# A change to a kernel

A Trainium2 kernel in raw Bass. Each change is traced through the code before it is run; then its result is given, and at the end why.

## The inputs

From the reference program:

~~~python
D_MODEL = 1024
BATCH = 1
SEQ = 256
DEPTH = 2
N_MIXERS = 2
N_RG_LAYERS = (DEPTH + 1) // 2
N_NSA_LAYERS = DEPTH // 2
RMS_EPS = 1e-6
D_FF = 4 * D_MODEL
D_RNN = D_MODEL
RG_BLOCKS = 4
RG_BLOCK_W = D_RNN // RG_BLOCKS
CONV_W = 4
RG_C = 8.0
N_HEADS = 16
HEAD_DIM = D_MODEL // N_HEADS
N_KV_GROUPS = 4
HEADS_PER_GROUP = N_HEADS // N_KV_GROUPS
CMP_LEN = 32
CMP_STRIDE = 16
CMP_RATIO = CMP_LEN // CMP_STRIDE
SLC_LEN = 64
N_SELECT = 16
WINDOW = 512
Q_BLOCK = 128
Q_COLS = N_HEADS * HEAD_DIM
KV_COLS = N_KV_GROUPS * HEAD_DIM
GATE_COLS = 3 * N_HEADS
NSA_IN_COLS = Q_COLS + 6 * KV_COLS + GATE_COLS
ALIBI_MAX = 8.0
NEG_INF = -1e30
FORCE_BONUS = 1e4
CHUNK = 64
N_A = DEPTH // 2
N_B = DEPTH - N_A
ALPHA = (2.0 * DEPTH) ** 0.25
BETA = (8.0 * DEPTH) ** -0.25
A_HEAD_DIM = 64
A_HEADS = D_MODEL // A_HEAD_DIM
LORA_W = 64
LORA_A = 64
LORA_G = 128
GN_EPS = 64e-5
B_HEAD_DIM = 64
B_HEADS = D_MODEL // (2 * B_HEAD_DIM)
SUBLN_EPS = 1e-5
REL_BUCKETS = 32
REL_MAX_DIST = 128
def setup_inputs(seed=0):
    out = dict(first_inputs(seed))
    for name, value in second_inputs(seed + 1).items():
        if name != "x":
            out[name + "_2"] = value
    return out
def setup_inputs(seed=0):
    import zlib
    import numpy as np
    out = dict(_drawn_inputs(seed))
    spreads = {}
    factors = {'norm_mix': 4.052,
     'norm_final': 2.861,
     'rg_b_a': 8.0,
     'rg_b_x': 8.0,
     'nsa_b_gate': 51.377,
     'nsa_pe_k': 60.474,
     'nsa_pe_v': 39.862,
     'a_w1_2': 5.345,
     'a_w2_2': 5.247,
     'a_a0_2': 6.697,
     'a_lnx_g_2': 16.612,
     'a_lnx_b_2': 44.118,
     'b_lam_2': 3.976,
     'b_subln_g_2': 5.523,
     'norm_ffn': 3.864}
    for name, (base, spread) in spreads.items():
        noise = np.random.default_rng([zlib.crc32(name.encode()), seed]).standard_normal(out[name].shape)
        drawn = base * np.exp(spread * noise) if base else spread * noise
        out[name] = __import__('jax').numpy.asarray(drawn.astype(out[name].dtype))
    for name, factor in factors.items():
        out[name] = (out[name] * factor).astype(out[name].dtype)
    return out
~~~

## The kernel

This version passes the check below. Parts that the changes do not touch are left out, as marked.

~~~python
import math
from contextlib import ExitStack
import concourse.bass as bass
import numpy as np
from concourse import mybir
P = 128
D = 1024
T = 256
NC = D // P
FF = 4 * D
TILE = 4096
RING = 3
RMS_EPS = 1e-6
LN_EPS = 1e-5
GN_EPS = 64e-5
# ... lines 16 to 20 left out
DH = 64
CMP_LEN, CMP_STRIDE = 32, 16
NCMP = T // CMP_STRIDE - 1
CH = 64
NT = T // CH
# ... lines 26 to 29 left out
NORMS = 9
# ... lines 31 to 67 left out
TURN, BANK, USE = {}, [], []
def _turns(name, n, first=None):
    TURN[name] = len(BANK)
# ... lines 71 to 115 left out
for _n, _w in [("w_k", 4), ("w_h", 1), ("a_h", 1), ("g_h", 1), ("w_z", 4), ("a_z", 4), ("kk", 1), ("g_z", 4), ("kk_b", 4),
               ("w_r", 4), ("w_v", 4), ("bonus", 4), ("vt", 4), ("gram_b", 8), ("gram_l", 4), ("bt", 4),
               ("gram_k", 8), ("kt", 4)]:
# ... lines 119 to 122 left out
for _t in range(NT):
    _turns(("wkv", _t), 4 if _t < NT - 1 else 3)
for _n, _w in [("gn_m", 4), ("gn_v", 1), ("gn_b", 4)]:
# ... lines 126 to 128 left out
for _n, _w in [("da_v", 4), ("da_q", 4), ("da_k", 4), ("bias", 6)]:
# ... lines 130 to 149 left out
def build(nc, weights, params, consts, rows, heads, t5, x_in, out):
# ... lines 151 to 157 left out
    with ctx:
        def sb(name, shape, dt=f32):
            return ctx.enter_context(nc.sbuf_tensor(name, shape, dt))
# ... lines 161 to 163 left out
        work = sb("work", [P, 17, NC * T])
        x = sb("x", [P, 2, D])
# ... lines 166 to 169 left out
        nst = sb("nst", [P, 20 * 2 * NORMS])
        zeros = sb("zeros", [P, P], bf16)
        def over(name, i, shape):
            return nc.alloc_sbuf_tensor_at(name, shape, f32r, offset=work_at + 4 * NC * T * i)
        psum = ctx.enter_context(nc.psum_tensor("psum", [P, 8, 512], f32))
# ... lines 175 to 180 left out
        spread_at = (con_at + 4 * (T + 2 * 2 * 8 * NCMP + 2 - D)) // 32 * 32
        spread = nc.alloc_sbuf_tensor_at("spread", [16, D], f32, offset=spread_at)
# ... lines 183 to 210 left out
        SM_NLAM, SM_GSUB, SM_LAM, SM_BGATE, SM_SP = 560, 562, 564, 566, 568
        SM_HALF_A, SM_HALF_X = 624, 632
# ... lines 213 to 219 stand in the diff
        def units(i):
            return work[:, i, :].rearrange("p (c n t) -> p c n t", c=NC, n=NT)
        rw_y = units(RW_Y)
        rw_ar = work[:, 4:6, :].rearrange("p a f -> p (a f)").rearrange("p (c n a t) -> p c n a t", c=NC, n=NT, a=2)
        rw_gk = work[:, 2:4, :].rearrange("p a f -> p (a f)").rearrange("p (c n t) -> p c n t", c=NC, n=NT)
        rw_gb = work[:, 8:10, :].rearrange("p a f -> p (a f)").rearrange("p (c n t) -> p c n t", c=NC, n=NT)
        rw_s = work[:, RW_X, 0:512].rearrange("p (c i) -> p c i", c=NC)
        rw_g = work[:, RW_X, 512:1024].rearrange("p (c i) -> p c i", c=NC)
        rw_u = work[:, RW_X, 1024:1536].rearrange("p (c i) -> p c i", c=NC)
        head_rstd = small[0:16, 0:T]
# ... lines 230 to 240 left out
        sems = {}
        def sig(name):
# ... lines 243 to 248 stand in the diff
        params_in = sig("params_in")
        x_loaded = [sig(f"x_loaded{th}") for th in range(2)]
# ... lines 251 to 263 left out
        def bank(q, n=512):
            return psum[:, BANK[q], 0:n]
        def bank2(q, a=2):
            return psum[:, BANK[q], :].rearrange("p (a t) -> p a t", a=a)
# ... lines 268 to 271 left out
        def read_out(eng, q):
            eng.wait_ge(bank_taken[BANK[q]], USE[q] + 1)
# ... lines 274 to 288 left out
        class Count:
            def __init__(self, eng):
                self.eng, self.n, self.last = eng, {}, None
            def done(self, ins, name):
                self.n[name] = self.n.get(name, 0) + 1
                self.last = name
                ins.then_inc(sig(name), 1)
            def taken(self, ins, q):
                self.last = f"bank_taken{BANK[q]}"
                self.n[self.last] = USE[q] + 1
                ins.then_inc(bank_taken[BANK[q]], 1)
            def settle(self):
                self.eng.wait_ge(sig(self.last), self.n[self.last])
        block = ctx.enter_context(nc.Block())
        @block.sync
        def _(sp):
# ... lines 305 to 309 left out
            sp.dma_start(scales[:, 0, :], bass.AP(rows.tensor, 0, [[0, P], [1, D]])).then_inc(sig("first_row_in"), 16)
# ... lines 311 to 329 left out
        def _(pe):
            mm = nc.tensor.matmul
            def open_bank(q):
                if USE[q]:
                    pe.wait_ge(bank_taken[BANK[q]], USE[q])
            def idle(q, n):
                for _ in range(n):
                    mm(bank(q), zeros[:, :], view(zeros[:, 0:1], [[0, 512]]), start=True, stop=True)
# ... lines 338 to 703 left out
            def lora_up(q, w, at, n, out_rows, src, ready):
                pe.wait_ge(sig("mixed"), 4 * ready)
                open_bank(q)
                for k in range(NC):
                    last = mm(psum[out_rows, BANK[q], 0:T], w[:, at + k * n:at + k * n + n], src[:, k, :],
                              start=(k == 0), stop=(k == NC - 1))
                last.then_inc(bank_filled, 1)
            def lora_down(q0, w, at, rows, hid, hid_turn):
                read_out(pe, hid_turn)
                for m in range(NC):
# ... lines 714 to 716 left out
                    last = mm(bank2(q)[:, m % 2, :], w[rows, at + m * P:at + m * P + P], hid,
# ... lines 718 to 728 left out
            def head_rows(q, src, ready, counts):
                open_bank(q)
                for c in range(NC):
                    if c % 2 == 0:
                        pe.wait_ge(sig(ready), counts[c // 2])
                    last = mm(psum[0:16, BANK[q], 0:T], cst("head")[:, 14 - 2 * c:30 - 2 * c], src[:, c, :],
                              start=(c == 0), stop=(c == NC - 1))
                last.then_inc(bank_filled, 1)
            def head_spread(q0):
                for c in range(NC):
# ... lines 739 to 741 left out
                    last = mm(bank2(q)[:, c % 2, :], spread[:, c * P:c * P + P], head_rstd, start=True, stop=True)
                    if c % 2:
                        last.then_inc(bank_filled, 1)
            def per_unit(q, c0, fn, width):
                open_bank(q)
                for c in range(c0, c0 + 512 // (NT * width)):
                    for tc in range(NT):
                        for hf in range(2):
                            at = ((c - c0) * NT + tc) * width
                            lhsT, rhs = fn(half(hf), c, tc)
                            last = mm(psum[half(hf), BANK[q], at:at + width], lhsT, rhs, start=True, stop=True)
# ... lines 753 to 766 left out
            lora_down(TURN["w_z"], w, 2048, slice(0, 64), lora_h[0:64, 0, :], TURN["w_h"])
            lora_down(TURN["a_z"], w, 2048, slice(64, 128), lora_h[64:128, 0, :], TURN["a_h"])
# ... lines 769 to 775 stand in the diff
                    pe.wait_ge(sig("r_split"), k // 2 + 1)
            def v_in(k):
# ... lines 778 to 797 left out
            for i in range(4):
                per_unit(TURN["bt"] + i, 2 * i, swap(chunks(RW_B)), CH)
            for c in range(NC):
                per_unit(TURN["gram_k"] + c, c, lambda hf, c, tc: (
                    chunks(RW_K)[hf, c, tc * CH:tc * CH + CH],
                    rw_ar[hf, c, tc, :, :].rearrange("p a t -> p (a t)")), 2 * CH)
            for i in range(4):
                per_unit(TURN["kt"] + i, 2 * i, swap(chunks(RW_K)), CH)
            for l in range(1, LEVELS):
                pe.wait_ge(sig("inv_masked"), l)
                for i in range(4):
# ... lines 809 to 811 left out
                    else:
                        pe.wait_ge(sig("inv_first"), 2)
                    per_unit(TURN[("inv_t", l)] + i, 2 * i, lambda hf, c, tc: (
                        units(RW_LM)[hf, c, tc, :], units(RW_X)[hf, c, tc, :]), CH)
                for i in range(4):
                    read_out(pe, TURN[("inv_t", l)] + i)
                    if l < LEVELS - 1:
                        per_unit(TURN[("inv_xy", l)] + 2 * i, 2 * i, lambda hf, c, tc: (
                            rw_y[hf, c, tc, :], units(RW_T1)[hf, c, tc, :]), CH)
                        per_unit(TURN[("inv_xy", l)] + 2 * i + 1, 2 * i, lambda hf, c, tc: (
                            units(RW_T1)[hf, c, tc, :], rw_y[hf, c, tc, :]), CH)
                    else:
                        per_unit(TURN[("inv_xy", l)] + i, 2 * i, lambda hf, c, tc: (
                            units(RW_T1)[hf, c, tc, :], rw_y[hf, c, tc, :]), CH)
            for i in range(4):
                read_out(pe, TURN[("inv_xy", LEVELS - 1)] + i)
                read_out(pe, TURN["vt"] + i)
                read_out(pe, TURN["bt"] + i)
                read_out(pe, TURN["kt"] + i)
            for c in range(NC):
                read_out(pe, TURN["gram_k"] + c)
            for tc in range(NT):
                q = TURN[("wkv", tc)]
                def heads(q, terms, first=True, final=True):
                    if first:
                        open_bank(q)
                    for c in range(NC):
                        for i, term in enumerate(terms):
                            for hf in range(2):
                                lhsT, rhs = term(half(hf), c)
                                last = mm(psum[half(hf), BANK[q], c * CH:c * CH + CH], lhsT, rhs,
# ... lines 843 to 846 left out
                state, y = q + 2, q + 3 if tc < NT - 1 else q + 2
                heads(q, [lambda hf, c: (rw_gk[hf, c, tc, 0:CH], units(RW_VT)[hf, c, tc, :])], True, tc == 0)
                heads(y, [lambda hf, c: (units(RW_VT)[hf, c, tc, :], rw_gk[hf, c, tc, CH:2 * CH])], True, False)
# ... lines 850 to 855 left out
                if tc < NT - 1:
                    heads(state, [lambda hf, c: (units(RW_KT)[hf, c, tc, :], units(RW_VT)[hf, c, tc, :])], True, False)
                read_out(pe, q + 1)
                if tc < NT - 1:
                    heads(state, [lambda hf, c: (units(RW_BT)[hf, c, tc, :], rw_u[hf, c, :])], False, True)
                heads(y, [lambda hf, c: (rw_u[hf, c, :], rw_gb[hf, c, tc, CH:2 * CH])], False, True)
            read_out(pe, TURN[("wkv", NT - 1)] + 2)
            head_sums(TURN["gn_m"], buf(RW_YO))
            head_rows(TURN["gn_v"], chunks(RW_TMP2), "gn_sq", [1, 2, 3, 4])
            open_bank(TURN["gn_b"])
            idle(TURN["gn_b"], 8)
            pe.wait_ge(sig("gn_rstd"), 1)
# ... lines 868 to 881 left out
            for i in range(6):
                q = TURN["bias"] + i
# ... lines 884 to 932 left out
        def _(act):
# ... lines 934 to 936 left out
            def filled(q):
                act.wait_ge(bank_filled, q + 1)
# ... lines 939 to 949 left out
            def stat(i, th, at=0):
                at += 20 * (2 * i + th)
                return nst[:, at:at + 1]
            def square(i, th, n):
                if i:
                    read_out(act, ACC[i][(th, n)])
                else:
                    act.wait_ge(x_loaded[th], 16)
# ... lines 958 to 965 stand in the diff
                done(A(act_split[:, 4 * n:4 * n + 4, 0, P * th:P * th + P], bank2(q, 4), ACT.Copy), "acts_high")
            def norm(i, next_tile=None):
                def out(th):
                    for n in range(2):
                        if i == 4:
                            q = TR[4][(th, n)]
                            filled(q)
                            taken(A(chunks(RW_X8)[:, 4 * n:4 * n + 4, P * th:P * th + P], bank2(q, 4), ACT.Copy), q)
# ... lines 974 to 1005 left out
            def mlp(layer, next_tile):
# ... lines 1007 to 1010 left out
                def first_high(th):
                    q = TURN[("up", layer, 0)] + 1 + 2 * th
                    filled(q)
                    done(A(up_split[:, :, 0, P * th:P * th + P], bank2(q, 4), ACT.Copy), "first_high")
# ... lines 1015 to 1031 left out
                    elif next_tile:
                        split(next_tile)
            def values_high(dst, src, i, ready, name):
# ... lines 1035 to 1041 stand in the diff
            act.wait_ge(params_in, 16)
            act.wait_ge(sig("conv_padded"), 1)
            def conv_in(i):
                q = TURN[f"rg_x{i // 2}"] + i % 2
                filled(q)
                A(rg_xp[:, 2 * i:2 * i + 2, 3:3 + T], bank2(q), ACT.Copy)
                for m in range(2):
                    c = 2 * i + m
                    ins = A(chunks(RG_XC)[:, c, :], bank2(q)[:, m, :], ACT.Identity, scale=col("conv_w", 24 + c),
                            bias=col("conv_b", c))
# ... lines 1052 to 1061 left out
            taken(A(tv_rows[0:8, :], psum[0:8, BANK[q], 0:384], ACT.Copy), q)
# ... lines 1063 to 1070 left out
            def output_branch(i):
                q = TURN[("rg_y", i)]
                filled(q)
                taken(A(chunks(RG_Y)[:, 2 * i:2 * i + 2, :], bank2(q), ACT.Copy), q)
            def gates_in(i):
                for blk in (2 * i, 2 * i + 1):
                    for g, (dst, bias) in enumerate(((RG_R, "b_a"), (RG_I, "b_x"))):
                        q = TURN[("rg_gates", i)] + 2 * (blk % 2) + g
                        filled(q)
                        for m in range(2):
                            c = 2 * blk + m
                            ins = A(chunks(dst)[:, c, :], bank2(q)[:, m, :], ACT.Tanh, scale=0.5,
                                    bias=small[:, (SM_HALF_A if g == 0 else SM_HALF_X) + c:][:, 0:1])
                        taken(ins, q)
            def decay(i):
                a, x2, u = (buf(b)[:, 1024 * i:1024 * i + 1024] for b in (RG_A, RG_R, RG_U))
                act.wait_ge(sig("rg_rate"), i + 1)
                done(A(a, x2, ACT.Exp, scale=-1.0), "rg_decay")
# ... lines 1089 to 1099 left out
            for i in range(2):
                act.wait_ge(sig("rg_sq"), i + 1)
                u = buf(RG_U)[:, i * 1024:i * 1024 + 1024]
                done(A(u, u, ACT.Sqrt, scale=0.25), "rg_root")
# ... lines 1104 to 1108 left out
            taken(A(chunks(RG_Y)[:, 2:4, :], bank2(q), ACT.Gelu_apprx_tanh), q)
            values_high(xc_split, xc_raw, 0, "hy_raw", "hy_high")
            values_high(xc_split, xc_raw, 1, "hy_raw", "hy_high")
            for i in (2, 3):
                q = TURN[("rg_y", i)]
                filled(q)
                taken(A(chunks(RG_Y)[:, 2 * i:2 * i + 2, :], bank2(q), ACT.Gelu_apprx_tanh), q)
# ... lines 1116 to 1121 stand in the diff
            norm(2)
            split("nsa_c")
            w_gate = col("w_gate", 0, 8 * 48)
# ... lines 1125 to 1130 left out
            for kv in range(2):
                q = TURN["c_in"] + kv
                filled(q)
                taken(A(c_in[:, kv, :, :], bank2(q), ACT.Copy), q)
            q = TURN["lam"]
            filled(q)
            taken(A(small[:, SM_LAM:SM_LAM + 2], bank(q, 2), ACT.Exp, scale=float(D)), q)
            split("nsa_q1")
            def queries(i):
                q = TURN["q"] + i
                filled(q)
                taken(A(chunks(NSA_Q)[:, 2 * i:2 * i + 2, :], bank2(q), ACT.Copy, scale=DH ** -0.5), q)
# ... lines 1143 to 1150 left out
            taken(A(c_hid[:, 1, :], bank(q)[:, 32:32 + 2 * NCMP], ACT.Gelu_apprx_tanh), q)
            q = TURN["gate"]
            filled(q)
# ... lines 1154 to 1159 stand in the diff
            act.wait_ge(sig("c_logits"), 1)
            done(A(c_s, c_s, ACT.Exp), "c_exp")
            q = TURN["k"] + 1
            filled(q)
            taken(A(nsa_k[:, 1, :, :], bank2(q), ACT.Copy), q)
            for j in range(12):
# ... lines 1166 to 1169 left out
                if j < 8:
                    for th in range(2):
                        for u in (2 * j, 2 * j + 1):
                            read_out(act, TURN[("score", j)] + 2 * th + u % 2)
                            for br in range(2):
                                s = nsa_s[:, u % 6, th, br, 0:P * (th + 1)]
                                at = (u % 6) * 4 + th * 2 + br
                                ins = A(s, s, ACT.Exp, scale=-1.0, bias=small[:, SM_MAX + at:SM_MAX + at + 1],
# ... lines 1178 to 1192 left out
            mlp(1, None)
            norm(4)
            for i in range(4):
# ... lines 1196 to 1201 stand in the diff
            q = TURN["a_h"]
            filled(q)
            taken(A(lora_h[64:128, 0, :], psum[64:128, BANK[q], 0:T], ACT.Copy), q)
# ... lines 1205 to 1211 left out
            def sigmoids(name, dst, bias):
                for c in range(NC):
                    q = TURN[name] + c // 2
                    filled(q)
                    ins = A(chunks(dst)[:, c, :], bank2(q)[:, c % 2, :], ACT.Sigmoid, bias=col(bias, c))
                    if c % 2:
                        taken(ins, q)
            sigmoids("w_z", RW_SIG, "w0")
# ... lines 1220 to 1228 stand in the diff
                filled(q)
                taken(A(chunks(RW_G)[:, 2 * i:2 * i + 2, :], bank2(q), ACT.Copy), q)
            for i in range(4):
# ... lines 1232 to 1234 left out
            done(A(buf(RW_P), buf(RW_LC), ACT.Exp, scale=-KAPPA), "decay_p")
            act.wait_ge(sig("log_decay"), 2)
            done(A(buf(RW_SIG), buf(RW_SIG), ACT.Exp, scale=-KAPPA), "decay_prev")
            done(A(buf(RW_LC), buf(RW_LC), ACT.Exp, scale=KAPPA), "decay_inv")
            def receptance(i):
                q = TURN["w_r"] + i
                filled(q)
                taken(A(chunks(RW_R)[:, 2 * i:2 * i + 2, :], bank2(q), ACT.Copy), q)
# ... lines 1243 to 1249 left out
            for i in range(4):
                q = TURN["w_v"] + i
                taken(A(chunks(RW_V)[:, 2 * i:2 * i + 2, :], bank2(q), ACT.Copy), q)
            act.wait_ge(sig("decayed"), 4)
            for name, dst in (("vt", RW_VT), ("bt", RW_BT), ("kt", RW_KT)):
# ... lines 1255 to 1258 left out
            for l in range(1, LEVELS):
                for i in range(4):
                    q = TURN[("inv_t", l)] + i
                    filled(q)
                    taken(A(buf(RW_T1)[:, i * 512:i * 512 + 512], bank(q), ACT.Copy), q)
                if l < 5:
                    split("rw_o0", [l - 1])
            for tc in range(NT):
# ... lines 1267 to 1271 left out
                y = q + 3 if tc < NT - 1 else q + 2
                filled(y)
                taken(A(chunks(RW_YO)[:, :, tc * CH:tc * CH + CH],
                       bank(y).rearrange("p (c i) -> p c i", c=NC), ACT.Copy), y)
            for i in range(4):
# ... lines 1277 to 1284 stand in the diff
            norm(5, "up2_0")
            mlp(2, "da_v0")
            norm(6)
            split("da_v1")
            def feature_major(name, dst, i, scale=1.0):
                q = TURN[name] + i
                filled(q)
                taken(A(chunks(dst)[:, 2 * i:2 * i + 2, :], bank2(q), ACT.Copy, scale=scale), q)
# ... lines 1293 to 1298 left out
            feature_major("da_q", DA_Q, 0, DH ** -0.5)
            feature_major("da_q", DA_Q, 1, DH ** -0.5)
            split("da_k0")
            feature_major("da_q", DA_Q, 2, DH ** -0.5)
            feature_major("da_q", DA_Q, 3, DH ** -0.5)
# ... lines 1304 to 1309 left out
            for u in range(14):
                if u < 8:
                    for sub in range(2):
                        act.wait_ge(sig("da_logits"), 2 * u + sub + 1)
                        for th in range(2):
                            s = da_s[:, u % 4, sub, P * th:P + T * th]
                            at = (u % 4) * 4 + sub * 2 + th
                            ins = A(s, s, ACT.Exp, bias=small[:, SM_MAX + at:SM_MAX + at + 1],
# ... lines 1318 to 1335 left out
                if u >= 7 and u % 2 == 1:
                    i = (u - 7) // 2
                    act.wait_ge(sig("da_recip"), i + 1)
                    done(A(da_rstd[:, i % 2, :], da_rstd[:, i % 2, :], ACT.Sqrt), "da_rstd")
# ... lines 1340 to 1345 stand in the diff
            norm(8)
        @block.vector
        def _(dve):
# ... lines 1349 to 1351 left out
            def filled(q):
                dve.wait_ge(bank_filled, q + 1)
            def step(ins):
                done(ins, "vector_step")
# ... lines 1356 to 1362 left out
            def stat(i, th, at, n=1):
                at += 20 * (2 * i + th)
                return nst[:, at:at + n]
            def add_in(i, th, n):
                q = ACC[i][(th, n)]
                filled(q)
                if i < 5:
                    taken(V.tensor_tensor(xt(th, n), xt(th, n), bank(q), ALU.add), q)
                else:
                    taken(V.scalar_tensor_tensor(xt(th, n), xt(th, n), ALPHA, bank(q), ALU.mult, ALU.add), q)
# ... lines 1373 to 1389 stand in the diff
                                                    scales[:, 0, 512 * n:512 * n + 512], ALU.subtract, ALU.mult))
            def apply(i, th):
                dve.wait_ge(sig("norm_rstd"), 2 * i + th + 1)
                for n in range(2):
                    f = slice(512 * n, 512 * n + 512)
                    if i < 5:
                        dst = xt(th, n) if i == 4 else buf(XN)[:, D * th + 512 * n:D * th + 512 * n + 512]
                        ins = V.scalar_tensor_tensor(dst, xt(th, n), stat(i, th, 15), scales[:, 0, f],
                                                     ALU.mult, ALU.mult)
                    else:
                        settle()
                        ins = V.scalar_tensor_tensor(xt(th, n), xt(th, n), stat(i, th, 15), scales[:, 1, f],
                                                     ALU.mult, ALU.add)
                    done(ins, "out_ready" if i == 8 else "normed")
            def acts_low(i, th, n):
# ... lines 1405 to 1407 left out
                taken(V.tensor_tensor(act_split[:, c, 1, t], bank2(q, 4), act_split[:, c, 0, t].bitcast(f32),
# ... lines 1409 to 1445 left out
            def mlp(layer, next_tile):
# ... lines 1447 to 1450 left out
                def first_low(th):
# ... lines 1452 to 1454 left out
                    taken(V.tensor_tensor(up_split[:, :, 1, t], bank2(q, 4), up_split[:, :, 0, t].bitcast(f32),
# ... lines 1456 to 1478 left out
            def values_low(dst, src, i, ready, name):
                dve.wait_ge(sig(ready), i + 1)
# ... lines 1481 to 1486 stand in the diff
            sp, s1, s2, s4 = (small[:, SM_SP + 8 * i:SM_SP + 8 * i + 8] for i in (0, 3, 4, 6))
            step(V.tensor_scalar(s4, col("lam", 0, 8), -1.0, None, ALU.mult))
# ... lines 1489 to 1491 left out
            step(V.tensor_scalar(s1, sp, 2.0, None, ALU.add))
            settle()
            step(V.reciprocal(s2, s1))
# ... lines 1495 to 1501 left out
            def conv(i):
                read_out(dve, TURN[f"rg_x{i // 2}"] + i % 2)
                for j in (2, 1, 0):
                    if j < 2:
                        settle()
                    for c in (2 * i, 2 * i + 1):
                        xc = chunks(RG_XC)[:, c, :]
                        ins = V.scalar_tensor_tensor(xc, rg_xp[:, c, j:j + T], col("conv_w", 8 * j + c), xc,
                                                     ALU.mult, ALU.add)
# ... lines 1511 to 1529 left out
            def rate(i):
# ... lines 1531 to 1533 left out
                done(V.scalar_tensor_tensor(r4, r4, 1.0, view(small[:, SM_SP + 8 + 4 * i:], [[1, 4], [0, T]]),
                                            ALU.add, ALU.mult), "rg_rate")
            def gated_input(i):
# ... lines 1537 to 1539 left out
                step(V.scalar_tensor_tensor(buf(RG_I)[:, s], buf(RG_I)[:, s], 1.0, buf(RG_XC)[:, s],
                                            ALU.add, ALU.mult))
            def decay_square(i):
                s = slice(i * 1024, i * 1024 + 1024)
                dve.wait_ge(sig("rg_a2"), i + 1)
                done(V.scalar_tensor_tensor(buf(RG_U)[:, s], buf(RG_R)[:, s], 1.0, buf(RG_U)[:, s],
                                            ALU.add, ALU.mult), "rg_sq")
# ... lines 1547 to 1554 left out
            for i in range(2):
# ... lines 1556 to 1559 left out
                for c in range(4 * i, 4 * i + 4):
                    ins = V.tensor_tensor_scan(chunks(RG_H)[:, c, :], chunks(RG_A)[:, c, :], chunks(RG_U)[:, c, :],
                                               0.0, ALU.mult, ALU.add)
# ... lines 1563 to 1643 left out
            def factors(j):
# ... lines 1645 to 1647 left out
                step(V.reciprocal(sums, sums))
# ... lines 1649 to 1652 left out
            def compressed_logits():
                for hf in range(2):
# ... lines 1655 to 1657 left out
                    taken(V.tensor_tensor(s, bank(q, 256).rearrange("p (a n) -> p a n", n=16)[:, :, 0:NCMP],
                                          cst("cmp_bias").rearrange("p (h a n) -> p h a n", h=2, n=NCMP)[:, hf, :, :],
                                          ALU.add), q)
# ... lines 1661 to 1664 left out
            def compressed_probs():
                dve.wait_ge(sig("c_exp"), 1)
                step(V.tensor_reduce(csum, c_s, AX.X, ALU.add))
                settle()
                step(V.reciprocal(csum, csum))
# ... lines 1670 to 1713 left out
            def mix(i, dst, name):
                for c in range(NC):
                    ins = V.scalar_tensor_tensor(dst(c), chunks(RW_XX)[:, c, :], col("mu", 8 * i + c),
                                                 chunks(RW_X8)[:, c, :], ALU.mult, ALU.add)
# ... lines 1718 to 1734 left out
            for i in range(4):
                read_out(dve, TURN["w_z"] + i)
                for c in (2 * i, 2 * i + 1):
                    ins = V.tensor_tensor_scan(chunks(RW_LC)[:, c, :], cst("seg"), chunks(RW_SIG)[:, c, :], 0.0,
                                               ALU.mult, ALU.add)
# ... lines 1740 to 1751 stand in the diff
                kk = buf(RW_KK)[:, 512 * i:512 * i + 512]
                filled(q)
                taken(V.tensor_tensor(kk, kk, bank(q), ALU.mult), q)
# ... lines 1755 to 1758 left out
            for c in range(NC):
                ins = V.tensor_scalar(chunks(RW_TMP)[:, c, :], chunks(RW_B)[:, c, :], -1.0, col("k_a", c),
                                      ALU.add, ALU.mult)
            step(ins)
            settle()
            step(V.scalar_tensor_tensor(buf(RW_K), buf(RW_TMP), 1.0, buf(RW_K), ALU.add, ALU.mult))
# ... lines 1765 to 1769 left out
            def units_of(i):
                return work[:, i, :].rearrange("p (u t) -> p u t", t=CH)
# ... lines 1772 to 1781 left out
            done(V.scalar_tensor_tensor(ar[:, :, 0, :], units_of(RW_KK), -1.0, units_of(RW_SIG), ALU.mult, ALU.mult),
                 "decayed")
            dve.wait_ge(sig("decay_p"), 1)
            done(V.tensor_tensor(ar[:, :, 1, :], units_of(RW_R), units_of(RW_P), ALU.mult), "decayed")
# ... lines 1786 to 1792 left out
            for i in range(4):
# ... lines 1794 to 1796 left out
                taken(V.scalar_tensor_tensor(buf(RW_V)[:, s], bank(q), float(DH), buf(RW_V)[:, s],
                                             ALU.mult, ALU.mult), q)
            gram_mask = view(cst("gram_mask"), [[0, NT], [1, 2 * CH]])
            for c in range(NC):
                q = TURN["gram_b"] + c
                filled(q)
                taken(V.tensor_tensor(rw_gb[:, c, :, :], bank2(q, NT), gram_mask, ALU.mult), q)
            for i in range(4):
                q = TURN["gram_l"] + i
# ... lines 1806 to 1815 stand in the diff
            for c in range(NC):
# ... lines 1817 to 1827 stand in the diff
                    x8 = units_of(RW_X)[:, 8 * i:8 * i + 8, :]
                    y8 = y_u[:, 8 * i:8 * i + 8, :]
                    if both:
                        q = TURN[("inv_xy", l)] + 2 * i
                        filled(q + 1)
                        taken(V.tensor_tensor(x8, x8, bank2(q, 8), ALU.add), q)
# ... lines 1834 to 1837 left out
                    taken(V.tensor_tensor(y8, y8, bank2(q, 8), ALU.add), q)
                if both:
                    split("rw_o0", [l - 1])
            for tc in range(NT):
                if tc < NT - 1:
# ... lines 1843 to 1845 left out
                    if tc:
                        taken(V.tensor_tensor(s, s, bank(q), ALU.add), q)
# ... lines 1848 to 1850 left out
                    done(V.tensor_tensor(rw_s, rw_s, view(rw_pc[:, :, tc:tc + 1], [[NT, NC], [0, CH]]), ALU.mult),
                         "state_next")
                    settle()
                for c in (2 * tc, 2 * tc + 1):
                    v, g = chunks(RW_V)[:, c, :], chunks(RW_G)[:, c, :]
                    read_out(dve, TURN["g_z"] + c // 2)
                    step(V.scalar_tensor_tensor(v, v, col("lnx_b", c), g, ALU.add, ALU.mult))
# ... lines 1858 to 1863 left out
                taken(V.tensor_tensor(y, y, bank(q), ALU.subtract), q)
            for i in range(4):
# ... lines 1866 to 1876 stand in the diff
                filled(q)
                y = chunks(RW_YO)[:, c, :]
# ... lines 1879 to 1884 stand in the diff
                    gn_out(i + 1)
                values_low(act_split, act_raw, i, "y_high", "y_split")
# ... lines 1887 to 1892 left out
            for i in range(6):
                q = TURN["bias"] + i
# ... lines 1895 to 1901 left out
            for u in range(15):
                if u < 8:
                    if u >= 4:
                        filled(TURN[("dpT", u - 4)])
                    for sub in range(2):
# ... lines 1907 to 1909 left out
                        taken(V.tensor_tensor(s, bank(q, 384), da_bias[:, u, :], ALU.add), q)
# ... lines 1911 to 1917 left out
                if 1 <= u <= 8:
# ... lines 1919 to 1921 left out
                    step(V.reciprocal(small[:, at:at + 4], small[:, at:at + 4]))
# ... lines 1923 to 1929 left out
                    for th in range(2):
                        s = da_s[:, v % 4, 0, P * th:P + T * th]
                        ins = V.scalar_tensor_tensor(s, da_s[:, v % 4, 1, P * th:P + T * th],
                                                     small[:, at + 2 + th:at + 3 + th], s, ALU.mult, ALU.add)
                    done(ins, "da_mixed")
                if 6 <= u <= 12 and u % 2 == 0:
# ... lines 1936 to 1939 left out
                    taken(V.tensor_scalar(r, bank(q), float(D // P), SUBLN_EPS, ALU.mult, ALU.add), q)
                    settle()
                    done(V.reciprocal(r, r), "da_recip")
# ... lines 1943 to 1956 left out
        def _(pool):
            def load_rows(i):
                at, n = ROW_AT[i], 1 if i < 5 else 2
                pool.dma_start(scales[:, 0:n, :].rearrange("p r d -> p (r d)"),
                               bass.AP(rows.tensor, at * D, [[0, P], [1, n * D]])).then_inc(sig("rows_in"), 16)
# ... lines 1962 to 1967 left out
            def step(ins):
                done(ins, "pool_step")
                settle()
# ... lines 1971 to 1973 left out
            step(G.tensor_scalar(s3, s2, 1.0 / 17, 1.0 / 15, ALU.mult, ALU.add))
            for k in (13, 11, 9, 7, 5, 3, 1):
                step(G.tensor_tensor(s3, s3, s2, ALU.mult))
                step(G.tensor_scalar(s3, s3, 1.0 / k, None, ALU.add))
# ... lines 1978 to 1980 left out
            done(G.tensor_tensor(sp_up, s3, s4, ALU.add), "sp_done")
# ... lines 1982 to 2000 left out
                                            ALU.mult).then_inc(sig("probs_scaled"), 1)
            next_rows(4)
# ... lines 2003 to 2010 stand in the diff
                m = cst("inv_mask")[:, l * CH:l * CH + CH]
                nc.gpsimd.tensor_tensor(lm, gb_u[:, :, 0, :], view(m, [[0, 32], [1, CH]]),
                                        ALU.mult).then_inc(sig("inv_masked"), 1)
            pool.wait_ge(bank_filled, TURN[("wkv", NT - 2)] + 4)
# ... lines 2015 to 2024 left out
def _down(w):
    return [w[i * 512:i * 512 + 512].reshape(4, P, D).transpose(1, 0, 2).reshape(P, TILE)
# ... lines 2027 to 2031 left out
def _pad(a, w):
    out = np.zeros((P, w), np.float32)
# ... lines 2034 to 2037 left out
def _consts():
# ... lines 2039 to 2044 left out
    bias = np.zeros((P, 2, 2, 8, NCMP))
    for hf in range(2):
        for th in range(2):
            for j in range(8):
                dd = p + P * th - (n * CMP_STRIDE + CMP_LEN - 1)[None, :]
                bias[:, hf, th, j] = np.where(dd >= 0, -slope((2 * (j // 4) + hf) * 4 + j % 4) * dd, -MASKED)
    c["cmp_bias"] = bias.reshape(P, -1)
    c["cmp_valid"] = np.concatenate([p >= CMP_LEN - 1, p + P >= CMP_LEN - 1], 1)
    c["ident"] = np.eye(P)
    c["mean_d"] = np.full((P, P), 1.0 / D)
    c["mean_head"] = np.kron(np.eye(2), np.full((DH, DH), 1.0 / DH))
    c["head"] = np.where(np.arange(30)[None, :] - 14 == p // DH, 1.0, 0.0)
    c["seg"] = np.broadcast_to(np.arange(T) % CH != 0, (P, T))
    s, t = (p % CH), np.arange(CH)[None, :]
    c["gram_mask"] = np.concatenate([s < t, s <= t], 1)
# ... lines 2060 to 2063 left out
    c["flip"] = np.eye(P)[::-1]
# ... lines 2065 to 2071 left out
def _weights(i):
    t = []
    w = i["rg_w_in"][0]
    t += _tiles(w[:, D:])
    y0, y1 = _tiles(w[:, :D])
# ... lines 2077 to 2080 left out
    order = np.concatenate([np.arange(h * DH, h * DH + DH) for h in _head_order()])
    kv = [w[:, D + b * 256:D + b * 256 + 256] for b in range(6)]
    t += _tiles(np.concatenate([kv[3], kv[5]], 1))
    t += _tiles(np.concatenate([kv[0], kv[1]], 1))
    w1 = np.stack([i["nsa_w1_k"][0], i["nsa_w1_v"][0]]).reshape(2, CMP_LEN, DH, DH)
    w1 = w1.transpose(2, 0, 1, 3).reshape(DH, TILE)
    t += _tiles(w[:, :D][:, order])
# ... lines 2088 to 2096 left out
    t += _tiles(i["b_w_kv_2"][:, D:]) + _tiles(i["b_w_q_2"][0]) + _tiles(i["b_w_kv_2"][:, :D])
# ... lines 2098 to 2100 left out
def _params(i):
# ... lines 2102 to 2104 left out
    v["w_gate"] = i["nsa_w_in"][0][:, D + 6 * 256:][:, cols].reshape(8, P, 48).transpose(1, 0, 2).reshape(P, -1)
# ... lines 2106 to 2139 left out
~~~

## The check

Each version is built for the chip and then run in the instruction-level simulator with its race detector on. The run must end, and the outputs must be finite and agree with the reference within bounds. A version can fail by a data race, a semaphore race, a deadlock, NaN or inf, wrong values, a read of memory that it has not written, or a refusal by the build. The simulator fills memory that was never written with NaN and refuses most reads of bytes that still belong to an earlier tile.

## Change 1, to the kernel above

~~~diff
--- before.py
+++ after.py
@@ -213,7 +213,7 @@
         RW_MIX_K, RW_MIX_W, RW_MIX_A, RW_MIX_G = 4, 5, 6, 7
         RW_X8, RW_XX, RW_K, RW_KK, RW_SIG, RW_B, RW_G, RW_R, RW_TMP = 8, 9, 10, 11, 12, 13, 14, 15, 16
         RW_V, RW_VT, RW_P, RW_LC = 6, 7, 8, 9
-        RW_X, RW_BT, RW_T1, RW_KT, RW_LM, RW_Y = 11, 12, 15, 16, 10, 13
+        RW_X, RW_BT, RW_T1, RW_KT, RW_LM, RW_Y = 11, 12, 10, 16, 15, 13
         RW_YO, RW_TMP2 = 10, 15
         v_split = over("v_split", 6, [P, NC, 2, T])
         v_raw = work[:, 6:8, :].rearrange("p a f -> p (a f)").rearrange("p (c s t) -> p c s t", c=NC, s=2)
@@ -243,6 +243,7 @@
             if name not in sems:
                 sems[name] = ctx.enter_context(nc.semaphore(name))
             return sems[name]
+        ln_eps, gn_eps = nst[:, 18:19], nst[:, 38:39]
         slot_full = [sig(f"slot_full{i}") for i in range(RING)]
         bank_filled = sig("bank_filled")
         bank_taken = [sig(f"bank_taken{i}") for i in range(8)]
@@ -769,7 +770,7 @@
             head_rows(TURN["kk"], chunks(RW_TMP), "kk_sq", [1, 1, 2, 2])
             lora_down(TURN["g_z"], w, 3072, slice(0, 128), lora_h[:, 1, :], TURN["g_h"])
             pe.wait_ge(sig("spread_in"), 16)
-            pe.wait_ge(sig("kk_recip"), 1)
+            pe.wait_ge(sig("kk_rstd"), 1)
             head_spread(TURN["kk_b"])
             def r_in(k):
                 if k % 2 == 0:
@@ -958,8 +959,13 @@
                 at = D * th + 512 * n
                 done(A(buf(JUNK)[:, at:at + 512], xt(th, n), ACT.Square, accum_out=stat(i, th, n)), "norm_sq")
             def root(i, th):
-                act.wait_ge(sig("norm_recip"), 2 * i + th + 1)
-                done(A(stat(i, th, 15), stat(i, th, 15), ACT.Sqrt, scale=float(D) if i < 5 else 1.0), "norm_rstd")
+                act.wait_ge(sig("norm_var"), 2 * i + th + 1)
+                if i < 5:
+                    done(A(stat(i, th, 15), stat(i, th, 14), ACT.Ln, scale=1.0 / D), "norm_log")
+                else:
+                    done(A(stat(i, th, 15), stat(i, th, 13), ACT.Ln, bias=ln_eps), "norm_log")
+                settle()
+                done(A(stat(i, th, 15), stat(i, th, 15), ACT.Exp, scale=-0.5), "norm_rstd")
             def acts_high(i, th, n):
                 q = TR[i][(th, n)]
                 filled(q)
@@ -1035,7 +1041,7 @@
                 act.wait_ge(sig(ready), i + 1)
                 done(A(dst[:, 2 * i:2 * i + 2, 0, :], src[:, 2 * i:2 * i + 2, 1, :], ACT.Copy), name)
             act.wait_ge(sig("zeroed"), 1)
-            A(stat(0, 0, 19), zeros[:, 0:1], ACT.Sqrt)
+            act.preload_act_table_set("natural_log_exp_and_others")
             norm(0, "rg_x0")
             act.wait_ge(sig("sp_abs"), 1)
             done(A(small[:, SM_SP:SM_SP + 8], small[:, SM_SP:SM_SP + 8], ACT.Exp, scale=-1.0), "sp_exp")
@@ -1116,6 +1122,7 @@
             split("rg_o0", [2, 3])
             values_high(xc_split, xc_raw, 2, "hy_raw", "hy_high")
             values_high(xc_split, xc_raw, 3, "hy_raw", "hy_high")
+            act.preload_act_table_set("natural_log_exp_and_others")
             split("rg_o1")
             norm(1, "up0_0")
             mlp(0, "nsa_v")
@@ -1154,6 +1161,7 @@
             act.wait_ge(sig("gate_bias"), 1)
             taken(A(gate_rows, psum[0:48, BANK[q], 0:T], ACT.Tanh, scale=0.5,
                     bias=small[0:48, SM_BGATE:SM_BGATE + 1]), q)
+            act.preload_act_table_set("natural_log_exp_and_others")
             q = TURN["k"]
             filled(q)
             taken(A(nsa_k[:, 0, :, :], bank2(q), ACT.Copy), q)
@@ -1196,6 +1204,7 @@
                 q = TURN["w_k"] + i
                 filled(q)
                 taken(A(chunks(RW_K)[:, 2 * i:2 * i + 2, :], bank2(q), ACT.Copy), q)
+            act.preload_act_table_set("sigmoid_and_others")
             q = TURN["w_h"]
             filled(q)
             taken(A(lora_h[0:64, 0, :], psum[0:64, BANK[q], 0:T], ACT.Tanh), q)
@@ -1220,9 +1229,11 @@
             for i in range(4):
                 values_high(act_split, act_raw, i, "r_raw", "r_high")
             sigmoids("a_z", RW_B, "a0")
-            q = TURN["kk"]
-            filled(q)
-            taken(A(head_rstd, psum[0:16, BANK[q], 0:T], ACT.Sqrt), q)
+            act.preload_act_table_set("natural_log_exp_and_others")
+            read_out(act, TURN["kk"])
+            done(A(head_rstd, head_rstd, ACT.Ln), "kk_log")
+            settle()
+            done(A(head_rstd, head_rstd, ACT.Exp, scale=-0.5), "kk_rstd")
             split("rw_r0")
             for i in range(4):
                 q = TURN["g_z"] + i
@@ -1277,8 +1288,11 @@
                 s = slice(i * 512, i * 512 + 512)
                 read_out(act, TURN["gn_m"] + i)
                 done(A(buf(RW_TMP2)[:, s], buf(RW_YO)[:, s], ACT.Square), "gn_sq")
-            act.wait_ge(sig("gn_recip"), 1)
-            done(A(head_rstd, head_rstd, ACT.Sqrt), "gn_rstd")
+            q = TURN["gn_v"]
+            filled(q)
+            taken(A(head_rstd, psum[0:16, BANK[q], 0:T], ACT.Ln, scale=1.0 / DH, bias=gn_eps[0:16, :]), q)
+            settle()
+            done(A(head_rstd, head_rstd, ACT.Exp, scale=-0.5), "gn_rstd")
             for i in range(4):
                 values_high(act_split, act_raw, i, "y_raw", "y_high")
             split("rw_o1")
@@ -1340,6 +1354,7 @@
                 if u >= 8 and u % 2 == 0:
                     values_high(act_split, act_raw, (u - 8) // 2, "o_raw", "o_high")
             values_high(act_split, act_raw, 3, "o_raw", "o_high")
+            act.preload_act_table_set("natural_log_exp_and_others")
             split("da_o1")
             norm(7, "up3_0")
             mlp(3, None)
@@ -1373,17 +1388,16 @@
                     settle()
                     step(V.bn_stats(stat(i, th, 6 * n, 6), xt(th, n)))
             def stats(i, th):
-                v, r = stat(i, th, 14), stat(i, th, 15)
+                v = stat(i, th, 14)
                 if i < 5:
                     dve.wait_ge(sig("norm_sq"), 4 * i + (4 if th else 2 if i % 2 == 0 else 3))
-                    step(V.scalar_tensor_tensor(v, stat(i, th, 0), D * RMS_EPS, stat(i, th, 1), ALU.add, ALU.add))
+                    done(V.scalar_tensor_tensor(v, stat(i, th, 0), D * RMS_EPS, stat(i, th, 1), ALU.add, ALU.add),
+                         "norm_var")
                 else:
                     settle()
-                    step(V.bn_aggr(stat(i, th, 12, 2), stat(i, th, 0, 12).rearrange("p (a b) -> p a b", a=2)))
+                    done(V.bn_aggr(stat(i, th, 12, 2), stat(i, th, 0, 12).rearrange("p (a b) -> p a b", a=2)),
+                         "norm_var")
                     settle()
-                    step(V.tensor_scalar(v, stat(i, th, 13), LN_EPS, None, ALU.add))
-                settle()
-                done(V.reciprocal(r, v), "norm_recip")
                 if i >= 5:
                     for n in range(2):
                         step(V.scalar_tensor_tensor(xt(th, n), xt(th, n), stat(i, th, 12),
@@ -1481,6 +1495,8 @@
                 c = slice(2 * i, 2 * i + 2)
                 done(V.tensor_tensor(dst[:, c, 1, :], src[:, c, 1, :], dst[:, c, 0, :].bitcast(f32), ALU.subtract), name)
             done(V.memset(zeros[:, :], 0.0), "zeroed")
+            step(V.memset(ln_eps, LN_EPS))
+            step(V.memset(gn_eps, GN_EPS))
             done(V.memset(rg_xp[:, :, 0:3], 0.0), "conv_padded")
             norm(0, "rg_x0")
             dve.wait_ge(params_in, 16)
@@ -1740,12 +1756,11 @@
             done(ins, "log_decay")
             settle()
             done(V.tensor_tensor(buf(RW_SIG), buf(RW_LC), buf(RW_SIG), ALU.subtract), "log_decay")
+            q = TURN["kk"]
+            filled(q)
+            taken(V.tensor_scalar(head_rstd, psum[0:16, BANK[q], 0:T], 1e-24, None, ALU.max), q)
             for i in range(4):
                 values_low(act_split, act_raw, i, "r_high", "r_split")
-            read_out(dve, TURN["kk"])
-            step(V.tensor_scalar(head_rstd, head_rstd, 1e-12, None, ALU.max))
-            settle()
-            done(V.reciprocal(head_rstd, head_rstd), "kk_recip")
             split("rw_r0")
             for i in range(4):
                 q = TURN["kk_b"] + i
@@ -1806,10 +1821,6 @@
                 filled(q)
                 taken(V.tensor_tensor(units_of(RW_X)[:, 8 * i:8 * i + 8, :], bank2(q, 8),
                                       view(cst("inv_mask0"), [[0, 8], [1, CH]]), ALU.mult), q)
-            for c in range(NC):
-                q = TURN["gram_k"] + c
-                filled(q)
-                taken(V.tensor_tensor(rw_gk[:, c, :, :], bank2(q, NT), gram_mask, ALU.mult), q)
             y_u = units_of(RW_Y)
             gb_u = work[:, 8:10, :].rearrange("p a f -> p (a f)").rearrange("p (u a t) -> p u a t", a=2, t=CH)
             eye = view(cst("diag"), [[0, 32], [1, CH]])
@@ -1817,11 +1828,16 @@
                 read_out(dve, TURN["gram_b"] + c)
             for i in range(4):
                 read_out(dve, TURN["gram_l"] + i)
+            done(V.tensor_tensor(units_of(RW_X), units_of(RW_X), eye, ALU.add), "inv_first")
+            filled(TURN["bt"] + 3)
             step(V.tensor_tensor(y_u, gb_u[:, :, 0, :], view(cst("inv_mask"), [[0, 32], [1, CH]]), ALU.mult))
             settle()
-            done(V.tensor_tensor(units_of(RW_X), units_of(RW_X), eye, ALU.add), "inv_first")
             done(V.tensor_tensor(y_u, y_u, eye, ALU.add), "inv_first")
             settle()
+            for c in range(NC):
+                q = TURN["gram_k"] + c
+                filled(q)
+                taken(V.tensor_tensor(rw_gk[:, c, :, :], bank2(q, NT), gram_mask, ALU.mult), q)
             for l in range(1, LEVELS):
                 both = l < LEVELS - 1
                 for i in range(4):
@@ -1866,11 +1882,6 @@
                 y = buf(RW_YO)[:, 512 * i:512 * i + 512]
                 dve.wait_ge(sig("gn_sq"), i + 1)
                 step(V.tensor_tensor(y, y, buf(RW_G)[:, 512 * i:512 * i + 512], ALU.mult))
-            q = TURN["gn_v"]
-            filled(q)
-            taken(V.tensor_scalar(head_rstd, psum[0:16, BANK[q], 0:T], 1.0 / DH, GN_EPS, ALU.mult, ALU.add), q)
-            settle()
-            done(V.reciprocal(head_rstd, head_rstd), "gn_recip")
             def gn_out(i):
                 q = TURN["gn_b"] + i
                 c = slice(2 * i, 2 * i + 2)
@@ -1879,6 +1890,7 @@
                 taken(V.tensor_tensor(y, y, bank2(q), ALU.mult), q)
                 settle()
                 done(V.tensor_tensor(act_raw[:, c, 1, :], y, chunks(RW_V)[:, c, :], ALU.add), "y_raw")
+            settle()
             gn_out(0)
             for i in range(4):
                 if i < 3:
@@ -2003,8 +2015,7 @@
             pool.dma_start(spread[:, :], heads).then_inc(sig("spread_in"), 16)
             gb_u = work[:, 8:10, :].rearrange("p a f -> p (a f)").rearrange("p (u a t) -> p u a t", a=2, t=CH)
             lm = work[:, RW_LM, :].rearrange("p (u t) -> p u t", t=CH)
-            pool.wait_ge(sig("inv_first"), 2)
-            pool.wait_ge(bank_filled, TURN["kt"] + 4)
+            pool.wait_ge(sig("inv_first"), 1)
             for l in range(1, LEVELS):
                 if l > 1:
                     pool.wait_ge(bank_filled, TURN[("inv_t", l - 1)] + 4)
~~~

### Trace

1. Inventory, in diff order.
- Constants: `RW_T1` moves from 15 to 10, `RW_LM` from 10 to 15.
- `ln_eps`, `gn_eps` name columns 18 and 38 of `nst`.
- PE waits on `kk_rstd` instead of `kk_recip` before `head_spread`.
- ACT `root` waits on `norm_var`, then runs Ln, settle, Exp. The Sqrt warm-up into column 19 goes.
- Six more places load a table set explicitly.
- The `kk` bank is now emptied by DVE, and ACT runs Ln and Exp on `head_rstd`.
- The `gn_v` bank is now emptied by ACT with Ln, followed by Exp.
- DVE `stats` ends at `norm_var`. Two memsets are added.
- DVE `gram_k` evacuation moves behind `inv_first`. A `filled(TURN["bt"] + 3)` is added, and X's identity add precedes Y's mask.
- DVE gets a `settle()` before `gn_out(0)`.
- Pool waits for `inv_first` 1, and its wait on `kt` goes.

2. Epsilon columns. `stat` starts at 20*(2*i+th). Tile (0,0) uses offsets 0 to 15 of columns 0 to 19, and tile (0,1) uses 20 to 35. Columns 18 and 38 therefore lie outside `bn_stats` (0 to 11), `bn_aggr` (12, 13) and columns 14 and 15. The width is 20*2*9 = 360, so both are in bounds. The writers are `step(V.memset(ln_eps, LN_EPS))` and its twin, before `conv_padded`. ACT executes `act.wait_ge(sig("conv_padded"), 1)` long before its first read of `ln_eps` at i = 5. The Trainium skill's ScalarE page calls VectorE's queue strict FIFO, and the memsets precede that signal. For `gn_eps`, `gn_eps[0:16, :]` is [16,1] beside a 16-partition input. Both are written before use.

3. Norm arithmetic. For i < 5, column 14 holds stat0 + D*eps + stat1, which is D*(ms + eps). Ln with scale 1/D and Exp with scale -0.5 give (ms + eps)^-0.5. The old form was sqrt(D / v), the same number. For i >= 5, column 13 is the variance from `bn_aggr`, and `bias=ln_eps` adds 1e-5. This also matches.

4. Norm counts. `norm_var` is incremented once per (i, th), in either branch. The wait is 2*i+th+1: 1 for (0,0), 11 for (5,0), 18 for (8,1). With 9 norms and 2 halves there are 18 increments. Between Ln and Exp on ACT, `settle()` waits on `norm_log`, also one per pair, so the in-place column 15 is complete. `norm_rstd` keeps its count. On DVE for i >= 5, `settle()` follows the `norm_var` increment, so `last` is `norm_var` and column 12 is complete before the subtraction. For i < 5 DVE later reads column 15 only after `norm_rstd`. No printed line still waits on `norm_recip`; unprinted lines cannot be judged.

5. Table sets. Is any function run with a set that lacks it? The skill's activation page lists exp and ln together in `natural_log_exp_and_others`, tanh in `sigmoid_and_others`, and cheap functions in every set. After `gate`, the next functions are Copy and Exp. After `w_k`, Tanh and Sigmoid follow. After `a_z`, Ln, Exp and Copy follow. The page also says the compiler back end inserts a load before any activation that needs one, which covers Gelu and Sqrt elsewhere. The explicit loads touch no tensor.

6. The `kk` path. PE fills `kk`; DVE runs `filled(q)` and takes it with max 1e-24 into `head_rstd`. ACT then runs `read_out(act, TURN["kk"])`, Ln, settle on `kk_log`, and Exp with `kk_rstd`. PE waits for `kk_rstd` 1. One engine takes the bank once, so USE stays right. max(s, 1e-24)^-0.5 equals 1/max(sqrt(s), 1e-12), and Ln gets about -55, which is finite.

7. Could the earlier DVE wait on `kk` block a cycle? DVE now waits for it before `values_low(..., "r_high", "r_split")`. PE reaches `kk` after `w_z` and `a_z`. ACT reaches the `a_z` evacuation after `r_high`, which needs `r_raw`. `r_split` is awaited only in `r_in`, after `head_spread(TURN["kk_b"])`. `kk_sq` and `r_raw` producers are unprinted, but on DVE the old `read_out(dve, TURN["kk"])` and `r_high` waits stood directly after this point, with only `values_low` between, which produces neither. The cycle does not exist.

8. The `gn` path. ACT signals `gn_sq` four times, PE runs `head_rows` and fills `gn_v`, and ACT takes it: Ln(sum/64 + 64e-5). `settle()` waits on that bank's taken count, USE+1, then Exp signals `gn_rstd`. PE has left `head_rstd` from `kk_b` long before, since `gn_v` is a later fill. The deleted DVE block held the settle that ordered `y * RW_G` before `gn_out`; the new `settle()` before `gn_out(0)` covers the last `vector_step`, and so the four products before it.

9. `RW_LM` at 15. That buffer was `RW_R`. Pool writes it after `inv_first` 1. The printed reader of `RW_R` is DVE's product with `RW_P` into `ar`, ahead of the `inv_first` instruction in DVE order. PE turns that may still run are `bt`, `gram_k` and `kt`; they read `RW_B`, `RW_K` and `rw_ar` (4, 5). ACT's concurrent copies go to 7, 12 and 16. None touches 15. Pool's source `gb_u` (8, 9) is complete, since `read_out(dve, TURN["gram_b"] + c)` precedes the increment. The old `kt` wait protected buffer 10, which is no longer the target. For l = 2, the wait on `inv_t` for l = 1 plus 4 still guards the rewrite.

10. `RW_T1` at 10, formerly `RW_K`. ACT writes it after `filled` of an `inv_t` turn. PE issues those after `gram_k` and `kt`, and matmuls complete in program order, so reads of `RW_K` are over. Later `RW_YO` (10) is written after a `wkv` fill, beyond the last `inv_xy` read of T1. `RW_TMP2` (15) is written after the last `inv_t` read of LM. Both reuses close.

11. `RW_Y` is 13, the old `RW_B`. Does the Y write now overtake PE reads? Previously the `gram_k` fills, issued after `bt`, covered this. Now `filled(TURN["bt"] + 3)` stands immediately before the write. It waits until all four `bt` fills are done, and `gram_k` and `kt` read `RW_K` instead. Closed. X's identity add follows `read_out` of all four `gram_l`. Y's mask is settled before the in-place add, and the final settle waits for `inv_first` 2, covering both.

12. Banks for delayed `gram_k`. DVE waits for `bt`+3 first; PE opens `bt` needing earlier turns only, which DVE and ACT already take. PE may then stall opening a bank behind an unread `gram_k`, but DVE needs nothing later than `bt` to reach it. PE waits for `inv_first` 2 and `inv_masked` 1 afterwards, and neither needs `kt`. `rw_gk` (2, 3) is first read after `read_out(pe, TURN["gram_k"] + c)`. No cycle appears.

13. Weighing. No fault was found. The riskiest new access is Pool's early write into buffer 15; it is closed by the `inv_first` increment behind the `ar` product and by the operands of `bt`, `gram_k` and `kt`. What remains is small: unprinted readers of `RW_R`, unprinted waits on removed names, and acceptance of the table loads. Ln and Exp table error on rstd should be small. The forecast is a pass.

Verdict before the run: it passes the check (chance of passing: 82 in 100).

### Result

The version passed the check. It also gave the right result on a Trainium2 chip.

## Why change 1 passed

A near version failed with a data race:

~~~text
RaceCondition: Single-core race (core 0)
READ(work) without proper synchronization with prior op WRITE(work) which is DVE instruction #851, but this READ is only synchronized with DVE instructions through #850.
Prior Instruction I-14153 : DVE TensorTensor wait:S[gn_sq]>=1 out=[dt.float32@work_set+20480:[[34816, 128], [1, 512]]] in=[dt.float32@work_set+20480:[[34816, 128], [1, 512]], dt.float32@work_set+28672:[[34816, 128], [1, 512]]] op=AluOpType.mult  update:S[vector_step]++1
[cut]
~~~

From that version to this one:

~~~diff
--- before.py
+++ after.py
@@ -1355,4 +1355,5 @@
                     values_high(act_split, act_raw, (u - 8) // 2, "o_raw", "o_high")
             values_high(act_split, act_raw, 3, "o_raw", "o_high")
+            act.preload_act_table_set("natural_log_exp_and_others")
             split("da_o1")
             norm(7, "up3_0")
@@ -1890,4 +1891,5 @@
                 settle()
                 done(V.tensor_tensor(act_raw[:, c, 1, :], y, chunks(RW_V)[:, c, :], ALU.add), "y_raw")
+            settle()
             gn_out(0)
             for i in range(4):
~~~

The weakest place is the group-norm tail on DVE. Four products write `RW_YO` through `step(...)`, which signals but does not wait, and `gn_out(0)` then multiplies the same bytes by the `gn_b` bank. In the kernel before the change, the removed `gn_v` block stood between them. Its `settle()` waited on that block's own bank count, behind the products in DVE order. The change moves that work to ACT, so the settle goes too. `filled(q)` in `gn_out` cannot replace it: `gn_b` follows `gn_rstd`, which depends on `gn_sq` and not on the products.

The added `settle()` waits for the last `vector_step`, and so for all four products.

The near version lacks that line, and also the table load before `split("da_o1")`, which touches no tensor and carries no semaphore wait or increment, and so cannot order these accesses. Its message names a DVE TensorTensor behind `gn_sq>=1` at element 20480 = 10 × 2048, with second input at 28672 = 14 × 2048: the i = 0 product of `RW_YO` and `RW_G`. The printed part of the message does not name the reader; likely it is the first multiply of `gn_out(0)`, covered only through #850.

The deciding rule comes from the message: a read needs a wait or an explicit drain that covers the DVE write before it, and with the reader inferred above this holds on one engine too. The Trainium skill's VectorE page agrees that the DRAIN does not make such a read safe, but says one intervening DVE op removed the staleness it measured. Three products intervene here, and the near version's chip behaviour is not run.

The trace in hindsight. The forecast was right. Step 8 decided it: it saw that the deleted block "held the settle that ordered `y * RW_G` before `gn_out`" and that the new `settle()` covers four products. Step 2 misattributes a fact: the ScalarE page does not call VectorE's queue strict FIFO. The TensorE and PSUM pages do, so the ordering it argues still stands. Step 13 ranked Pool's write into buffer 15 as riskiest; the near run shows the sharper risk was the one closed in step 8. Steps 4, 7, 9 and 13 leaned on unprinted lines: other uses of `norm_recip`, the producers of `kk_sq` and `r_raw`, and other readers of `RW_R`. The pass settles those for the checker, along with the table loads and the accuracy of Ln and Exp; the right result on the chip is a separate observation.

To carry over. When a block is moved from one engine to another, check whether a `settle()` inside it also ordered earlier writes on the old engine before later reads there, and whether any remaining wait depends on those writes.
